# A change to a kernel

A Trainium2 kernel in raw Bass. Each change is traced through the code before it is run; then its result is given, and at the end why.

## The inputs

From the reference program:

~~~python
D_MODEL = 1024
BATCH = 1
SEQ = 2048
DEPTH = 1
N_META = 16
RWKV_WIDTH = D_MODEL // 2
HEAD_DIM = 64
RWKV_HEADS = RWKV_WIDTH // HEAD_DIM
W_LORA = 64
A_LORA = 64
G_LORA = 128
RWKV_PROJ = 3 * RWKV_WIDTH + W_LORA + A_LORA + G_LORA
RWKV_SPLITS = [RWKV_WIDTH, 2 * RWKV_WIDTH, 3 * RWKV_WIDTH, 3 * RWKV_WIDTH + W_LORA, 3 * RWKV_WIDTH + W_LORA + A_LORA]
GN_EPS = 64e-5
S5_WIDTH = D_MODEL // 2
S5_GROUP = 16
S5_GROUPS = S5_WIDTH // S5_GROUP
S5_STATE = 64
N_BRANCH = 2
PROJ_WIDTH = RWKV_PROJ + S5_WIDTH + N_BRANCH * D_MODEL
D_FF = 2816
CONV_W = 3
RMS_EPS = 1e-6
kernel_name = "rwkv7_s5_gated_hybrid_block"
~~~

## The kernel

This version passes the check below. Parts that the changes do not touch are left out, as marked.

~~~python
import math
from contextlib import ExitStack
import concourse.bass as bass
from concourse import mybir
F32 = mybir.dt.float32
F32R = mybir.dt.float32r
BF16 = mybir.dt.bfloat16
ALU = mybir.AluOpType
ACT = mybir.ActivationFunctionType
P = 128
D_MODEL, SEQ, N_META = 1024, 2048, 16
T = N_META + SEQ
KD = D_MODEL // P
SLOTS = 2
RMS_EPS, GN_EPS = 1e-6, 64e-5
RWKV_WIDTH, HEAD_DIM = D_MODEL // 2, 64
PAIRS = RWKV_WIDTH // P
RWKV_PROJ = 3 * RWKV_WIDTH + 256
CHUNK = 64
CHUNKS = -(-T // CHUNK)
ROLE_A, ROLE_B, ROLE_K, ROLE_R, ROLE_V = range(5)
S5_GROUPS, S5_GROUP, S5_STATE = 32, 16, 64
S5_CHUNK = P // S5_GROUP
S5_CHUNKS = T // S5_CHUNK
# ... lines 25 to 27 left out
TAB = tuple((sum(TAB_WIDTHS[:j]), n) for j, n in enumerate(TAB_WIDTHS))
# ... lines 29 to 33 left out
UP_COLS = 512
UP_ROW = 516
K4 = RWKV_WIDTH // P
N_BLOCKS = 6
N_TOK = T // N_BLOCKS
COLUMNS = (("mu", M_RWKV), ("w0", PAIRS), ("a0", PAIRS), ("k_k", PAIRS), ("k_a", PAIRS), ("r_k", PAIRS), ("ln_g", PAIRS),
# ... lines 40 to 45 stand in the diff
    for bits in (8, 10):
        unit = 2.0 ** (math.floor(math.log2(rest)) - bits + 1)
        parts.append(math.floor(rest / unit) * unit)
        rest -= parts[-1]
    return parts + [rest]
# ... lines 51 to 57 left out
def norm_in_projection(nc, name, sems, psum, src, gain_rows, x_hi, x_lo, weight, consts, w_tiles, mu, s5_small, s5_bc, s5_tab, s5_u, s5_y, rwkv_out, gate_out, ident, pre,
                       lora, cols, roles_out, bonus_out, g_out, chunk_decay, last_stored):
    (split_hi, split_lo, products_done, evacuated, difference_ready, mixed_ready, stored, pad_ready, s5_stored) = sems(name, [
        "split_hi", "split_lo", "products_done", "evacuated", "difference_ready", "mixed_ready",
        ("stored", 2), "pad_ready", ("s5_stored", 2)])
    (small_loaded, act_small, small_ready, setup_own, setup_done, toep_zeroed, bc_loaded, b_products, b_ready, out_products, out_built,
     in_products, in_built, cs_products, cs_built, rho_copied, kernel_done, kernel_copied, skip_made, kernel_ready, e_turned, e_ready, tab_stored) = sems(name + "_tab", [
# ... lines 65 to 67 left out
    (tab_loaded, u_loaded, starts_cleared, injected, driven, inject_used, summed, scanned, state_ready, y_done, y_ready, y_stored) = sems(name + "_scan", [
        ("tab_loaded", 2), ("u_loaded", 2), "starts_cleared", "injected", "driven", "inject_used", "summed", "scanned", "state_ready", "y_done", "y_ready",
        ("y_stored", 2)])
    rows_loaded, gain_loaded, squares_done, std_ready, rstd_ready, unit_ready, turned, hi_ready, lo_ready, eps_ready = sems(name + "_norm", [
        ("rows_loaded", 4), "gain_loaded", "squares_done", "std_ready", "rstd_ready", "unit_ready", "turned", "hi_ready", "lo_ready", "eps_ready"])
    consts_loaded, weight_loaded = sems(name + "_first", ["consts_loaded", "weight_loaded"])
    (ups_loaded, decay_low_loaded, gate_low_loaded, rk_loaded, v_loaded, row_stored, g_stored, bonus_stored, roles_stored) = sems(name + "_role_dma", [
# ... lines 75 to 96 left out
    with ExitStack() as ctx:
        sb = lambda n, shape, dt=F32: ctx.enter_context(nc.sbuf_tensor(f"{name}_{n}", shape, dt))
        w_hi = sb("w_hi", [P, SLOTS, KD, P], F32R)
        w_lo = sb("w_lo", [P, SLOTS, KD, P], F32R)
        built = ExitStack()
        sb = lambda n, shape, dt=F32: built.enter_context(nc.sbuf_tensor(f"{name}_{n}", shape, dt))
        mixed = sb("mixed", [P, SLOTS, T])
# ... lines 104 to 117 left out
        sb = lambda n, shape, dt=F32: ctx.enter_context(nc.sbuf_tensor(f"{name}_{n}", shape, dt))
# ... lines 119 to 146 left out
        unit, gains, _ = carve((3, D_MODEL), (D_MODEL,), (D_MODEL // 2,))
# ... lines 148 to 159 left out
        with nc.Block() as block:
            @block.sync
            def _(sp):
# ... lines 163 to 172 left out
        WIDTHS = (416, 416, 416, 408, 408)
        NB = len(WIDTHS)
        STARTS = [sum(WIDTHS[:n]) for n in range(NB)]
# ... lines 176 to 205 left out
        col = lambda key, j: cols[:, COL[key] + j:COL[key] + j + 1]
# ... lines 207 to 232 left out
        def _(sp):
# ... lines 234 to 400 left out
        def _(pe):
# ... lines 402 to 583 left out
        def _(act):
# ... lines 585 to 588 left out
            def split(m, v):
                if isinstance(m, int) and m >= TILES:
                    return
                act.wait_ge(weight_loaded, 16 * m + 16)
                act.wait_ge(products_done, SLOTS * NB + FIRST_PRODUCTS - 1 if isinstance(m, int) and m == SLOTS else (m + 1) * NB)
                nc.scalar.activation(w_hi[:, v], weight[:], ACT.Copy).then_inc(split_hi, 1)
# ... lines 595 to 770 left out
        def _(dve):
# ... lines 772 to 776 left out
            def split(m, v):
                if isinstance(m, int) and m >= TILES:
                    return
                dve.wait_ge(split_hi, m + 1)
                V.tensor_tensor(w_lo[:, v], weight[:], w_hi[:, v].bitcast(F32), ALU.subtract).then_inc(split_lo, 1)
# ... lines 782 to 914 left out
            def tables(k):
                gs = bass.ds(2 * k, TWO)
                mult, sub, add = ALU.mult, ALU.subtract, ALU.add
# ... lines 918 to 1069 left out
            def scan_begins():
# ... lines 1071 to 1074 left out
                V.tensor_scalar(one_less[:], cols[:, COL["k_a"]:COL["k_a"] + PAIRS], -1.0, 1.0, ALU.mult, ALU.add).then_inc(ones_ready, 1)
# ... lines 1076 to 1085 left out
                bonus_of(*odd)
                roles_of(*odd)
            tile_loop(dve, tile, scan_begins, gate_tile, tail)
    def store_last_y(sp, done):
        for a in range(C):
# ... lines 1091 to 1097 stand in the diff
    WIDE = LANES * S
    (masks_loaded, pre_loaded, a_loaded, r_loaded, cleared, main_cleared, late_cleared, eps_set, unit_begun, load_begun, hold_begun) = sems(name, [
        "masks_loaded", "pre_loaded", "a_loaded", "r_loaded", "cleared", "main_cleared", "late_cleared", "eps_set", "unit_begun", "load_begun", "hold_begun"])
    (grams_done, masked, q_init, toks_done, toks_ready, x1_turned, x1_ready, lx_done, q_ready, xq_done, x_ready, xt_turned, xt_ready, held) = sems(name + "_pre", [
# ... lines 1102 to 1110 stand in the diff
        pre = sb("pre", [P, 5, LANES, PAIRS, S])
        ar = sb("ar", [P, 2, PAIRS, WIDE])
        grams = sb("grams", [P, LANES, 3, PAIRS, S])
        grams_held = sb("grams_held", [P, LANES, 3, PAIRS, S])
        toks = sb("toks", [P, LANES, 4, PAIRS, HEAD_DIM])
        toks_held = sb("toks_held", [P, LANES, 3, PAIRS, HEAD_DIM])
        l_t = sb("l_t", [P, LANES, PAIRS, S])
        x = sb("x", [P, LANES, PAIRS, S])
        q = sb("q", [P, LANES, PAIRS, HALF])
        q_last = sb("q_last", [P, LANES + 1, PAIRS, S])
        x_t = sb("x_t", [P, LANES, PAIRS, S])
        x_held = sb("x_held", [P, LANES, PAIRS, S])
# ... lines 1123 to 1130 left out
        flat = sb("flat", [P, 2, PAIRS, WIDE])
        post = sb("post", [P, 2, PAIRS, WIDE])
        block = ctx.enter_context(nc.Block())
        LEVELS, FIRST_LEVELS = 5, 3
        BOTH = (0, 1)
# ... lines 1136 to 1140 left out
        col = lambda key, j: cols[:, COL[key] + j:COL[key] + j + 1]
# ... lines 1142 to 1147 left out
        split = lambda t: t.rearrange("p (b i) c -> p b (i c)", b=2)
        YT_BANKS, WUM_BANKS = 4, 6
        def unit(first, place=0):
# ... lines 1151 to 1177 left out
        def _(sp):
# ... lines 1179 to 1181 left out
            def load_pre(g, *roles):
                t0, n = tokens_of(g)
                for r in roles:
                    src = v_dram if r == ROLE_V else prep[r]
                    for lane in BOTH if n == WIDE else (1,):
                        n_l = min(n, S)
                        at_t = t0 + lane * S if n == WIDE else t0
                        sp.dma_start(pre[:, r, lane, :, S - n_l:S], src[:, :, bass.ds(at_t, n_l)].rearrange("j p t -> p j t")).then_inc(pre_loaded, 16)
            def load_main(g, *roles):
                t0, n = tokens_of(g)
                for r in roles:
                    q_, sem = (0, a_loaded) if r == ROLE_A else (1, r_loaded)
                    sp.dma_start(ar[:, q_, :, WIDE - n:WIDE], prep[r][:, :, bass.ds(t0, n)].rearrange("j p t -> p j t")).then_inc(sem, 16)
            def load_post(g):
                t0, n = tokens_of(g)
                for q_, src in enumerate((gate_dram, bonus_dram)):
                    sp.dma_start(post[:, q_, :, WIDE - n:WIDE], src[:, :, bass.ds(t0, n)].rearrange("j p t -> p j t")).then_inc(post_loaded, 16)
            def at_level(g, sem, l):
                sp.wait_ge(sem[0], LEVELS * (g - 1) + l + 1)
            def loads_of(g):
# ... lines 1202 to 1223 left out
                sp.wait_ge(scaled, g - 1)
                sp.sem_inc(load_begun, 1)
                load_post(g - 1)
# ... lines 1227 to 1231 left out
            store_last_y(sp, last_y_stored)
            sp.wait_ge(toks_done[1], 1)
            sp.wait_ge(last_roles_stored, 16)
            load_pre(1, *ALL_ROLES)
            sp.wait_ge(late_cleared, 1)
            load_post(0)
            sp.wait_ge(toks_done[1], 2)
# ... lines 1239 to 1243 left out
            with nc.Fori(0, GROUPS - 3, engines=(sp.engine,), hint_back_edge=True) as i:
                loads_of(i + 2)
            sp.wait_ge(w_done, 2 * GROUPS - 3)
            load_main(GROUPS - 1, ROLE_A)
            sp.wait_ge(y_state, 2 * GROUPS - 3)
            load_main(GROUPS - 1, ROLE_R)
# ... lines 1250 to 1258 stand in the diff
            half = (slice(0, S), slice(S, WIDE))
            QUADS = (((0, 0, 0), (1, 1, 1)), ((0, 0, 1), (1, 1, 0)), ((0, 1, 0), (1, 0, 1)), ((0, 1, 1), (1, 0, 0)))
            ALL = (0, 1, 2, 3)
            HEADS, SWAPPED = range(2)
            def begin():
# ... lines 1264 to 1268 left out
            def products(first, layout, parts, quads=ALL, place=0, across=False, begins=True, ends=True):
                for quad in quads:
                    for p, (in_layout, weights, moving) in enumerate(parts):
                        for b, i, h in QUADS[quad]:
                            inner = i if layout == HEADS else h
                            bank, at_ = (inner, b) if across or in_layout != layout else (b, inner)
                            at_ = place * WIDE + at_ * S
# ... lines 1276 to 1483 left out
        def _(dve):
# ... lines 1485 to 1512 left out
            def updates(n, lanes, l, last=LEVELS - 1):
                for lane in lanes:
                    at(dve, xq_done[lane], LEVELS, seen(n, lane), l + 1)
                    if l < last:
                        x_even = even(x[:, lane], l)
                        V.tensor_tensor(x_even, x_even, by_block(across(lane_unit(lane))[:, :, :, 0:HALF], l), ALU.add).then_inc(x_ready[lane], 1)
                    else:
                        done(dve, u_done, 1, u_before(n, lane))
                        V.tensor_tensor(split(x_held[:, lane]), split(x_t[:, lane]), lane_unit(lane), ALU.add).then_inc(x_ready[lane], 1)
            def state(c, v):
                at(dve, m_done, 1, c, 1)
                done(dve, y_done, 1, c)
                V.tensor_tensor(pairs_of(m[:, 1 - v]), pairs_of(m[:, v]), across(unit(WUM_BANKS)), ALU.add).then_inc(m_half, 1)
                at(dve, m_half, 1, c, 1)
                V.tensor_tensor(m[:, 1 - v], m[:, 1 - v], chunk_decay[:, :, bass.ds(c, 1)].broadcast_to([P, PAIRS, HEAD_DIM]), ALU.mult).then_inc(m_ready, 1)
            OWN = 5
            wide_stat = lambda n: stat[:, n, :].unsqueeze(2).broadcast_to([P, PAIRS, HEAD_DIM])
            def norm_mean(c):
                at(dve, y_ready, 1, c, 1)
                V.tensor_reduce(stat[:, 0, :], y[:], mybir.AxisListType.X, ALU.add).then_inc(norm_own, 1)
                at(dve, norm_own, OWN, c, 1)
                V.tensor_scalar(stat[:, 0, :], stat[:, 0, :], 1.0 / HEAD_DIM, None, ALU.mult).then_inc(norm_own, 1)
                at(dve, norm_own, OWN, c, 2)
                V.tensor_tensor(y[:], y[:], wide_stat(0), ALU.subtract).then_inc(norm_own, 1)
# ... lines 1537 to 1542 stand in the diff
                at(dve, norm_own, OWN, c, 5)
                at(dve, y_turned, 1, c, 1)
                V.tensor_tensor(y_unit[:], y[:], wide_stat(3), ALU.mult).then_inc(normed, 1)
            def step(g, mains, pres):
                n = g + 1
                has_a = 0 in mains
# ... lines 1549 to 1559 stand in the diff
                masks_of(n, 0)
                first_x(n, 0)
                masks_of(n, 1)
                first_x(n, 1)
                if has_a:
                    state(a, 1)
# ... lines 1566 to 1569 left out
                for l in range(LEVELS):
                    if l > 0:
                        products(n, pres, l)
                    if l == LEVELS - 1 and has_a:
                        norm_divide(a)
                    updates(n, pres, l)
# ... lines 1576 to 1593 left out
        def _(act):
            A = nc.scalar
# ... lines 1596 to 1602 left out
            def toks_out(n, lane):
# ... lines 1604 to 1606 left out
                A.activation(toks[:, lane].rearrange("p r (b i) c -> p b r (i c)", b=2),
                             psum[:, YT_BANKS:YT_BANKS + 2, :].rearrange("p b (r x) -> p b r x", r=4), ACT.Copy).then_inc(toks_ready[lane], 1)
            def x1_out(n, lane):
                at(act, x1_turned[lane], 1, seen(n, lane), 1)
                A.activation(split(x_t[:, lane]), lane_unit(lane), ACT.Copy).then_inc(x1_ready[lane], 1)
            def turned_x(n, lanes, l):
                for lane in lanes:
                    at(act, xt_turned[lane], LEVELS - 1, seen(n, lane), l + 1)
                    A.activation(split(x_t[:, lane]), lane_unit(lane), ACT.Copy).then_inc(xt_ready[lane], 1)
            def w_out(c):
                at(act, w_done, 1, c, 1)
                done(act, u_done, 1, c)
                A.activation(pairs_of(w[:]), across(unit(WUM_BANKS)), ACT.Copy).then_inc(w_ready, 1)
            def u_out(c):
                at(act, u_done, 1, c, 1)
                done(act, y_done, 1, c)
                A.activation(pairs_of(u[:]), across(unit(WUM_BANKS)), ACT.Copy).then_inc(u_ready, 1)
            def y_out_of(c):
                at(act, y_done, 1, c, 1)
                done(act, normed, 1, c)
                A.activation(pairs_of(y[:]), across(unit(YT_BANKS)), ACT.Copy).then_inc(y_ready, 1)
            def squares(c):
                at(act, norm_own, 5, c, 3)
                A.activation(y_sq[:], y[:], ACT.Square).then_inc(sq_ready, 1)
            def deviation(c):
                at(act, norm_own, 5, c, 4)
                A.activation(stat[:, 2, :], stat[:, 1, :], ACT.Sqrt, scale=1.0 / HEAD_DIM, bias=eps[:]).then_inc(std_done, 1)
            def y_flat_out(g, parity, lane):
                at(act, y_turned, 1, chunk_of(g, lane), 2)
                act.wait_ge(lo_ready, g + 1)
                A.activation(flat[:, parity, :, lane * S:(lane + 1) * S].rearrange("p (b i) c -> p b i c", b=2),
                             unit(YT_BANKS).rearrange("p b (i c) -> p b i c", i=2), ACT.Copy).then_inc(y_flat, 1)
            def affine(g, parity):
# ... lines 1640 to 1645 stand in the diff
            def step(g, parity, mains, pres):
                n, o = g + 1, 1 - parity
                has_a = 0 in mains
                a, b = chunk_of(g, 0), chunk_of(g, 1)
# ... lines 1650 to 1655 stand in the diff
                    y_out_of(a)
                    w_out(b)
                    y_flat_out(g - 1, o, 1)
                    u_out(b)
                    squares(a)
# ... lines 1661 to 1673 stand in the diff
                if has_a:
                    u_out(a)
                toks_out(n, 0)
                x1_out(n, 0)
                toks_out(n, 1)
# ... lines 1679 to 1683 left out
                turned_x(n, pres, 0)
                w_out(b)
                u_out(b)
                turned_x(n, pres, 1)
                if has_pb:
                    y_flat_out(g - 1, o, 1)
                if has_a:
                    squares(a)
                turned_x(n, pres, 2)
                if has_pb:
                    affine(g - 1, o)
# ... lines 1695 to 1713 left out
        def _(pool):
            G = nc.gpsimd
            G.memset(pre[:, 3:5, 1].rearrange("p r j t -> p r (j t)"), 0.0).then_inc(cleared, 1)
            G.memset(ar[:, :, :, S:WIDE].rearrange("p q j t -> p (q j) t"), 0.0).then_inc(main_cleared, 1)
            G.memset(m[:], 0.0).then_inc(m_ready, 1)
            G.memset(post[:].rearrange("p q j t -> p (q j t)"), 0.0).then_inc(late_cleared, 1)
            G.memset(flat[:, 0].rearrange("p j t -> p (j t)"), 0.0).then_inc(late_cleared, 1)
            pool.wait_ge(late_cleared, 2)
            def hold(n, lane):
                k = seen(n, lane)
                at(pool, masked[lane], MASKED, k, MASKED)
                done(pool, y_done, 1, y_before(n, lane))
                pool.sem_inc(hold_begun, 1)
                G.tensor_copy(grams_held[:, lane], grams[:, lane]).then_inc(held[lane], 1)
                at(pool, toks_ready[lane], 1, k, 1)
                pool.sem_inc(hold_begun, 1)
                G.tensor_copy(toks_held[:, lane], toks[:, lane, 0:3]).then_inc(held[lane], 1)
            y_before = lambda n, lane: 2 * n - 2 + lane
            def gained(g, parity):
                at_cols = bass.ds(g * WIDE, WIDE)
                y_g = flat[:, parity]
                pool.wait_ge(affine_ready, PAIRS * g + PAIRS)
                pool.wait_ge(post_loaded, 32 * g + 32)
                G.tensor_tensor(y_g, y_g, post[:, 1], ALU.add).then_inc(shifted, 1)
                pool.wait_ge(shifted, g + 1)
                G.tensor_tensor(y_g, y_g, post[:, 0], ALU.mult).then_inc(scaled, 1)
# ... lines 1740 to 1765 stand in the diff
    NEXT_SPLITS = {1: (0,), 2: (1, 2), 3: (3, 4), 4: (5, 6, 7)}
    NEXT_ACTS_AT = 3
    with ExitStack() as ctx:
        y_hi, y_lo, w_hi, w_lo, sig, mixed = buffers
        raw = (raw_own[:], mixed[:, 1, 0:K4 * N_TOK].rearrange("p (k t) -> p k t", k=K4))
        LAST = KD // 2 - 1
        WIDTHS = (416, 416, 416, 408, 408)
        NB = len(WIDTHS)
        STARTS = [sum(WIDTHS[:n]) for n in range(NB)]
# ... lines 1775 to 1779 left out
        def tile_loop(eng, body, first=0):
# ... lines 1781 to 1795 left out
        def _(sp):
# ... lines 1797 to 1805 left out
            def load_gate_b(m, h):
                cols = slice(h * (T // 2), (h + 1) * (T // 2))
# ... lines 1808 to 1851 left out
        def _(pe):
# ... lines 1853 to 1859 left out
            def tile(m, i, u):
                pe.wait_ge(split_hi, PIECES * m + 1)
                pe.wait_ge(split_lo, PIECES * m + 1)
                for n in range(NB):
                    pe.wait_ge(a_mixed, m * NB + n + NB - A_BANKS + 1)
                    cols = slice(a_first + STARTS[n], a_first + STARTS[n] + WIDTHS[n])
                    product(psum[:, a_bank(u, n), 0:WIDTHS[n]], u, 0,
                            lambda k: ((w_hi, ya_hi[:, k, cols]), (w_hi, ya_lo[:, k, cols]), (w_lo, ya_hi[:, k, cols]))).then_inc(a_done, 1)
                for n in range(NB):
                    cols = slice(STARTS[n], STARTS[n] + WIDTHS[n])
                    pe.wait_ge(act_split_lo, act_blocks(n) * K4)
                    pe.wait_ge(split_hi, PIECES * m + PIECES)
                    pe.wait_ge(split_lo, PIECES * m + PIECES)
                    for j in range(2):
                        if j == 0:
                            pe.wait_ge(sig_ready, m * NB + n + 2)
                        else:
                            pe.wait_ge(za_used, m * NB + n + 2)
                        product(psum[:, glu_bank(u, n, j), 0:WIDTHS[n]], u, 2 - j,
                                lambda k: ((w_hi, y_hi[:, k, cols]), (w_hi, y_lo[:, k, cols]), (w_lo, y_hi[:, k, cols]))).then_inc(glu_done, 1)
            tile_loop(pe, tile)
            pe.wait_ge(sig_ready, 3 + KD * NB - 1)
            pe.wait_ge(za_used, 3 + KD * NB - 1)
        @block.scalar
        def _(act):
            act.sem_inc(sig_ready, 3)
            def split(m, u):
                if isinstance(m, int) and m >= KD:
                    return
                act.wait_ge(weight_loaded, 16 * m + 16)
# ... lines 1890 to 1896 stand in the diff
                    nc.scalar.activation(by_place(y_hi, k, n), place_first(raw[n % 2][:, k, :]), ACT.Copy).then_inc(act_split_hi, 1)
            def tile(m, i, u):
                if isinstance(m, int) and m == 0:
                    for n in range(3):
                        split_activations(n)
                split(m + 1, 1 - u)
                for n in range(NB):
                    if isinstance(m, int) and m == 0 and n + 3 < N_BLOCKS:
                        split_activations(n + 3)
                    act.wait_ge(glu_done, ((m + SLOTS) * NB + n) * 2 + 1)
                    act.wait_ge(mixed_ready, m * NB + n + NB - 1)
                    nc.scalar.activation(sig[:, (u * NB + n) % 2, 0:WIDTHS[n]], psum[:, glu_bank(u, n, 0), 0:WIDTHS[n]], ACT.Sigmoid).then_inc(sig_ready, 1)
                    if isinstance(m, int) and m == KD - 1:
                        for k in NEXT_SPLITS.get(n, ()):
                            act.wait_ge(next_w_loaded[k], 16)
                            nc.scalar.activation(next_w_hi[:, k, :], next_w_raw[:, k, :], ACT.Copy).then_inc(next_w_hi_done, 1)
                        if n == NEXT_ACTS_AT:
                            act.wait_ge(next_first_loaded, 32)
                            nc.scalar.activation(next_a_hi[:, 0], next_a_raw, ACT.Copy).then_inc(next_acts_hi, 1)
# ... lines 1916 to 1919 left out
        def _(dve):
            dve.sem_inc(za_used, 3)
            dve.sem_inc(next_acts_lo, 1)
            dve.sem_inc(a_mixed, NB)
            dve.sem_inc(mixed_ready, NB)
            def split(m, u):
                if isinstance(m, int) and m >= KD:
                    return
# ... lines 1928 to 1934 stand in the diff
                    nc.vector.tensor_tensor(by_place(y_lo, k, n), place_first(raw[n % 2][:, k, :]), by_place(y_hi, k, n).bitcast(F32), ALU.subtract).then_inc(act_split_lo, 1)
            def tile(m, i, u):
                dve.wait_ge(stored[u], 16 * i + 16)
                dve.wait_ge(gate_a_loaded, 16 * m + 16)
                for n in range(NB):
                    cols = slice(STARTS[n], STARTS[n] + WIDTHS[n])
                    dve.wait_ge(a_done, (m + SLOTS) * NB + n + 1)
                    nc.vector.tensor_tensor(mixed[:, u, cols], psum[:, a_bank(u, n), 0:WIDTHS[n]], gate[:, 0, cols], ALU.mult).then_inc(a_mixed, 1)
                    if isinstance(m, int) and m == 0 and n < 3:
                        split_activations(n)
                split(m + 1, 1 - u)
                for n in range(NB):
                    cols = slice(STARTS[n], STARTS[n] + WIDTHS[n])
# ... lines 1948 to 1951 left out
                    dve.wait_ge(glu_done, ((m + SLOTS) * NB + n) * 2 + 2)
                    dve.wait_ge(sig_ready, q + 1 + 3)
                    nc.vector.tensor_tensor(sig[:, (u * NB + n) % 2, 0:WIDTHS[n]], psum[:, glu_bank(u, n, 1), 0:WIDTHS[n]], sig[:, (u * NB + n) % 2, 0:WIDTHS[n]], ALU.mult).then_inc(za_used, 1)
                    dve.wait_ge(za_used, q + 1 + 3)
                    nc.vector.tensor_tensor(sig[:, (u * NB + n) % 2, 0:WIDTHS[n]], sig[:, (u * NB + n) % 2, 0:WIDTHS[n]], gate[:, 1, cols], ALU.mult).then_inc(term_ready, 1)
                    dve.wait_ge(term_ready, q + 1)
                    dve.wait_ge(a_mixed, (m + 2) * NB)
                    nc.vector.tensor_tensor(mixed[:, u, cols], mixed[:, u, cols], sig[:, (u * NB + n) % 2, 0:WIDTHS[n]], ALU.add).then_inc(mixed_ready, 1)
                    if isinstance(m, int) and m == KD - 1:
                        for k in NEXT_SPLITS.get(n, ()):
                            dve.wait_ge(next_w_hi_done, k + 1)
                            nc.vector.tensor_tensor(next_w_lo[:, k, :], next_w_raw[:, k, :], next_w_hi[:, k, :].bitcast(F32), ALU.subtract).then_inc(next_w_lo_done, 1)
# ... lines 1964 to 1970 left out
def token_projection(nc, name, sems, psum, acts, first_col, w_dram, k_tiles, passes, gain, residual, out, out_first, meta_tile, next_norm=None, early=None, begun=None):
# ... lines 1972 to 1981 left out
    weight_loaded, k_done, acts_loaded, evacuated, rows_loaded, summed, \
        squares_done, std_ready, rstd_ready, scaled, finished, stored, gain_loaded, eps_ready, meta_loaded = sems(name, [
            ("weight_loaded", 0 if begun else passes * k_tiles), "k_done", "acts_loaded", "evacuated", ("rows_loaded", 2), "summed", "squares_done", "std_ready", "rstd_ready", "scaled", "finished",
# ... lines 1985 to 1987 left out
    with ExitStack() as ctx:
        sb = lambda n, shape, dt: ctx.enter_context(nc.sbuf_tensor(f"{name}_{n}", shape, dt))
        if begun:
            a_raw, w_hi, w_lo, a_hi, a_lo, rows, sums, gains, squares, stat, eps = operands
        else:
            a_raw, first_raw, early_acts, early_weight, late_stored = early
            w_hi = sb("w_hi", [P, k_tiles, D_MODEL], F32R)
            w_lo = sb("w_lo", [P, k_tiles, D_MODEL], F32R)
# ... lines 1996 to 2005 left out
        if next_norm:
            next_x, next_first, next_gain, ident, next_loads = next_norm
# ... lines 2008 to 2020 left out
        def tiles(eng, ahead, body, part, first=0, with_last=True):
# ... lines 2022 to 2043 left out
        def flat(ap):
            return ap.rearrange("p a b -> p (a b)")
        @block.sync
        def _(sp):
            for u in range(SLOTS):
                sp.sem_inc(stored[u], 16)
            def load_acts(part, r, n, token):
                if not (begun and isinstance(r, int) and r == 1):
                    sp.wait_ge(acts_lo, r + (part * TILES + 1))
                src = acts[part * k_tiles:(part + 1) * k_tiles, :, bass.ds(token + first_col, n)]
# ... lines 2054 to 2101 left out
            if next_norm:
                for u in range(SLOTS):
                    sp.sem_inc(next_stored[u], 16)
                ahead = list(next_loads)
# ... lines 2106 to 2134 left out
        def _(pe):
# ... lines 2136 to 2162 left out
        def _(act):
# ... lines 2164 to 2166 left out
            for part in range(passes):
                def split(s, r, u, i, n, token):
                    if n == P and early and isinstance(s, int) and s == 0:
                        act.wait_ge(early_acts, 16)
                    elif n == P:
                        act.wait_ge(acts_loaded, 16 * s)
                    else:
                        act.wait_ge(meta_loaded, 16)
                    act.wait_ge(k_done, s * k_tiles if not isinstance(s, int) or s > 1 else k_tiles)
                    nc.scalar.activation(a_hi[:, u, :, 0:n], (a_raw if n == P else a_meta)[:, :, 0:n], ACT.Copy).then_inc(acts_hi, 1)
# ... lines 2177 to 2220 left out
        def _(dve):
# ... lines 2222 to 2232 left out
            for part in range(passes):
                def split(s, r, u, i, n, token):
                    dve.wait_ge(acts_hi, s + 1)
                    nc.vector.tensor_tensor(a_lo[:, u, :, 0:n], (a_raw if n == P else a_meta)[:, :, 0:n], a_hi[:, u, :, 0:n].bitcast(F32), ALU.subtract).then_inc(acts_lo, 1)
# ... lines 2237 to 2297 left out
def ffn_up(nc, name, sems, psum, x_space, x_raw, w_raw, w_sets, x_rest, x_sums, conv_w, conv_b, hidden_out, ahead):
# ... lines 2299 to 2305 left out
    with ExitStack() as ctx:
        sb = lambda n, shape, dt=F32: ctx.enter_context(nc.sbuf_tensor(f"{name}_{n}", shape, dt))
        w_hi = sb("w_hi", [P, 7, K4, P], F32R)
        w_lo = sb("w_lo", [P, 7, K4, P], F32R)
# ... lines 2310 to 2319 left out
        END = EDGE + UP_COLS
# ... lines 2321 to 2368 left out
        def _(sp):
# ... lines 2370 to 2399 left out
            def store(phase, m, half, done, count):
                sp.wait_ge(b_used[half], count + 2)
                cols = slice(phase * 2 * UP_COLS, (phase + 1) * 2 * UP_COLS)
# ... lines 2403 to 2448 left out
        def _(pe):
            pe.sem_inc(c21_done, 3)
            pe.sem_inc(c12_done, 3)
            def pair(phase, m, first, last, extra):
                g, u0, n = pair_of(phase, m), units_before(phase, m), n_units(phase)
                for step in range(7):
                    for v, part, c0, c1 in units(phase):
# ... lines 2456 to 2458 left out
                        freed, count = ((c21_done, u + 1 - n + 3), (c12_done, u + 1 - n + 3), (p1_copied, u + 1), (u2_copied, u + 1),
                                        (u3_copied, u + 1), (c11_done, u + 1), (c22_done, u + 1))[step]
                        out = psum[:, bank, 0:c1 - c0]
                        cols = slice(c0 - first_column(phase), c1 - first_column(phase))
# ... lines 2463 to 2476 left out
        def _(act):
# ... lines 2478 to 2504 left out
            def last_tap(phase, m, half):
# ... lines 2506 to 2513 left out
                nc.scalar.activation(hidden[:, half], a_pre[:, half, EDGE:EDGE + 2 * UP_COLS], ACT.Identity, scale=conv_w[:, bass.ds(2 * m + half + 2 * M_FF, 1)],
                                     bias=conv_b[:, bass.ds(2 * m + half, 1)]).then_inc(tap_done, 1)
# ... lines 2516 to 2568 left out
        def _(dve):
# ... lines 2570 to 2594 left out
            def x_sum(op):
                raw = lambda quarter: raw_of(quarter)[:, :, 0:END]
# ... lines 2597 to 2618 left out
            def added(phase, m, step, part, into, half, copied, done):
# ... lines 2620 to 2712 left out
def hybrid_block(nc, ins, out):
    dram = lambda name, shape: nc.dram_tensor("scratch_" + name, shape, F32).ap()
    rwkv_proj = dram("rwkv_proj", [M_RWKV, P, T])
    gates = dram("gates", [M_GATE, P, T])
# ... lines 2717 to 2722 left out
    mixed = dram("mixed", [KD, P, T])
# ... lines 2724 to 2727 left out
    with ExitStack() as ctx:
        in_use = []
        def sems(prefix, names):
            def new(n):
                in_use.append(nc.alloc_semaphore(f"{prefix}_{n}"))
                return in_use[-1]
            return [new(n) if isinstance(n, str) else [new(f"{n[0]}{j}") for j in range(n[1])] for n in names]
        def stage_ends(carried=()):
            done = [sem for sem in in_use if sem not in carried]
            nc.clear_and_free_semaphores(done)
            in_use[:] = carried
            nc.all_engine_barrier()
        psum = ctx.enter_context(nc.psum_tensor("psum", [P, 8, 512], F32))
        cols_t = ctx.enter_context(nc.sbuf_tensor("cols_sb", [P, N_COLS], F32))
        ident_t = ctx.enter_context(nc.sbuf_tensor("ident_sb", [P, P], F32))
        decay_t = ctx.enter_context(nc.sbuf_tensor("chunk_decay", [P, PAIRS, CHUNKS], F32))
        cols, ident, decay = cols_t[:], ident_t[:], decay_t[:]
        def normed_part(name, stack):
            return stack.enter_context(nc.sbuf_tensor(name, [P, KD, T], F32R))
        last_roles_stored, last_y_stored = sems("prep_chunk", ["last_roles_stored", "last_y_stored"])
        with ExitStack() as both:
            pre = both.enter_context(nc.sbuf_tensor("proj_pre", [P, 2 + T], F32))
            with ExitStack() as inner:
                x_hi, x_lo = normed_part("x_hi", inner), normed_part("x_lo", inner)
                w_first = inner.enter_context(nc.sbuf_tensor("proj_weight", [P, KD, P], F32))
                store_last_y = norm_in_projection(
                    nc, "proj", sems, psum, ins["h0"], ins["mix_pre"], x_hi, x_lo, w_first, ((cols, ins["columns"]), (ident, ins["identity"])),
                    ins["w_in_tiles"], cols[:, COL["mu"]:COL["mu"] + M_RWKV], ins["s5_small"], ins["s5_bc"], s5_tab, s5_u, s5_y, rwkv_proj, gates, ident, pre,
                    ins["lora"], cols, roles, bonus, rwkv_gate, decay, last_roles_stored)
            stage_ends([last_roles_stored, last_y_stored])
        with ExitStack() as inner:
            before = 2 * CHUNK - N_META
            y_hi, y_lo = (inner.enter_context(nc.sbuf_tensor(n, [P, PAIRS, before + T], F32R, side="right")) for n in ("rwkv_y_hi", "rwkv_y_lo"))
# ... lines 2761 to 2773 stand in the diff
            with ExitStack() as inner:
                up_weight = inner.enter_context(nc.sbuf_tensor("up_weight", [P, 2, 2, KD, P], F32))
                first_set_loaded, = sems("mixout_up", ["first_set_loaded"])
                with ExitStack() as first:
                    x_first = [first.enter_context(nc.sbuf_tensor(f"up_x_first{n}", [P, K4, UP_ROW], F32))[:] for n in range(6)]
                    sb = lambda n, shape, dt=F32, side=None: first.enter_context(nc.sbuf_tensor(f"mixout_{n}", shape, dt, side=side))
                    with ExitStack() as raw:
                        out_w_raw = raw.enter_context(nc.sbuf_tensor("mixout_w_raw", [P, KD, D_MODEL], F32, side="right"))
                    out_w_lo = sb("w_lo", [P, KD, D_MODEL], F32R, "right")
                    out_w_hi = sb("w_hi", [P, KD, D_MODEL], F32R, "right")
# ... lines 2784 to 2790 stand in the diff
                        out_a_raw = raw.enter_context(nc.sbuf_tensor("mixout_a_raw", [P, KD, P], F32))
                    out_a_lo = sb("a_lo", [P, SLOTS, KD, P], F32R)
                    out_w_loaded, out_w_hi_done, out_w_lo_done, out_first_loaded, out_acts_hi, out_acts_lo = sems("mix_mixout", [
                        ("w_loaded", KD), "w_hi_done", "w_lo_done", "first_loaded", "acts_hi", "acts_lo"])
# ... lines 2795 to 2801 stand in the diff
                                         (h_normed, x_first, cols[:, COL["ffn_pre"]:COL["ffn_pre"] + KD], ident,
                                          tuple((up_weight[:, part], ins["w_up_sets"][0, part], first_set_loaded) for part in range(2))),
                                         begun=(block, (first_acts[:, 0:KD, :], out_w_hi, out_w_lo, out_a_hi, out_a_lo, out_rows, out_sums, out_gains, out_squares,
                                                        out_stat, out_eps), out_w_hi_done, out_w_lo_done, out_acts_hi, out_acts_lo, mix_banks_free))
                stage_ends([first_set_loaded])
                carried = sems("up_down", ["first_acts_loaded", "first_weight_loaded", "late_stored"])
# ... lines 2808 to 2810 left out
                with ExitStack() as raw:
                    for n in SLOTS_FIRST:
                        raw.enter_context(nc.sbuf_tensor(f"up_x_held{n}", [P, K4, UP_ROW], F32))
                    for n in SLOT_ORDER[6:]:
                        x_raw[n] = raw.enter_context(nc.sbuf_tensor(f"up_x_raw{n}", [P, K4, UP_ROW], F32))[:]
                x_space = {n: inner.enter_context(nc.sbuf_tensor(f"up_x{n}", [P, K4, UP_ROW], F32R))[:] for n in SLOT_ORDER}
                ffn_up(nc, "up", sems, psum, x_space, x_raw, up_weight, ins["w_up_sets"], h_normed, up_sums, cols[:, COL["conv_w"]:COL["conv_w"] + CONV_W * M_FF],
                       cols[:, COL["conv_b"]:COL["conv_b"] + M_FF], hidden, (first_set_loaded, first_acts, first_weight, ins["w_down"][0], *carried))
            stage_ends(carried)
            token_projection(nc, "down", sems, psum, hidden, 0, ins["w_down"], M_FF // 2, 2, ins["ffn_post"], h1, out, 0, False,
                             early=(first_acts, first_weight, *carried))
        stage_ends()
# ... lines 2823 to 2878 left out
~~~

## The check

Each version is built for the chip and then run in the instruction-level simulator with its race detector on. The run must end, and the outputs must be finite and agree with the reference within bounds. A version can fail by a data race, a semaphore race, a deadlock, NaN or inf, wrong values, a read of memory that it has not written, or a refusal by the build. The simulator fills memory that was never written with NaN and refuses most reads of bytes that still belong to an earlier tile.

## Change 1, to the kernel above

~~~diff
--- before.py
+++ after.py
@@ -40,6 +40,7 @@
            ("ln_b", PAIRS), ("ffn_pre", KD), ("conv_w", CONV_W * M_FF), ("conv_b", M_FF))
 COL = {name: sum(n for _, n in COLUMNS[:j]) for j, (name, _) in enumerate(COLUMNS)}
 N_COLS = sum(n for _, n in COLUMNS)
+CHUNK_SPACE = 17776
 ROUNDER = 1.5 * 2.0 ** 23
 def two_pi_parts():
     parts, rest = [], 2 * math.pi
@@ -1091,7 +1092,7 @@
             dst = s5_y[:, (G - 1) * H:G * H, a, :].rearrange("n h c -> h n c")
             sp.dma_start(dst, y_t[a * H:(a + 1) * H, 1, :].rearrange("h (n c) -> h n c", n=N_BLOCKS)).then_inc(done, 16)
     return store_last_y
-def rwkv_chunks(nc, name, sems, psum, prep, v_dram, chunk_decay, masks_dram, bonus_dram, gate_dram, cols, y_hi, y_lo, last_roles_stored, store_last_y, last_y_stored, ident, next_loads):
+def rwkv_chunks(nc, name, sems, psum, prep, v_dram, chunk_decay, masks_dram, bonus_dram, gate_dram, cols, y_hi, y_lo, last_roles_stored, store_last_y, last_y_stored, ident, next_loads, next_split):
     NC_, S = CHUNKS, CHUNK
     LANES, HALF = 2, S // 2
     GROUPS = (NC_ + 1) // LANES
@@ -1102,9 +1103,9 @@
         ("grams_done", LANES), ("masked", LANES), ("q_init", LANES), ("toks_done", LANES), ("toks_ready", LANES), ("x1_turned", LANES), ("x1_ready", LANES),
         ("lx_done", LANES), ("q_ready", LANES), ("xq_done", LANES), ("x_ready", LANES), ("xt_turned", LANES), ("xt_ready", LANES), ("held", LANES)])
     (w_values, w_done, w_ready, u_done, u_ready, m_done, m_half, m_ready, y_state, y_done, y_ready, norm_own, sq_ready, std_done, normed, y_turned, y_flat,
-     post_loaded, affine_ready, shifted, scaled, hi_ready, lo_ready) = sems(name + "_main", [
+     post_loaded, last_post_loaded, affine_ready, shifted, scaled, hi_ready, lo_ready) = sems(name + "_main", [
         "w_values", "w_done", "w_ready", "u_done", "u_ready", "m_done", "m_half", "m_ready", "y_state", "y_done", "y_ready", "norm_own", "sq_ready", "std_done", "normed",
-        "y_turned", "y_flat", "post_loaded", "affine_ready", "shifted", "scaled", "hi_ready", "lo_ready"])
+        "y_turned", "y_flat", "post_loaded", "last_post_loaded", "affine_ready", "shifted", "scaled", "hi_ready", "lo_ready"])
     with ExitStack() as ctx:
         sb = lambda n, shape, dt=F32: ctx.enter_context(nc.sbuf_tensor(f"{name}_{n}", shape, dt))
         masks = sb("masks", [P, 9, S])
@@ -1250,9 +1251,13 @@
             sp.wait_ge(last_y_stored, 16 * S5_CHUNK)
             for buffer, source, sem in next_loads:
                 sp.dma_start(buffer, source).then_inc(sem, 16)
-            for g in (GROUPS - 2, GROUPS - 1):
-                sp.wait_ge(scaled, g)
-                load_post(g)
+            sp.wait_ge(scaled, GROUPS - 2)
+            load_post(GROUPS - 2)
+            sp.wait_ge(toks_done[1], GROUPS)
+            for q_, src in enumerate((gate_dram, bonus_dram)):
+                for lane in BOTH:
+                    at_t = T - WIDE + lane * S
+                    sp.dma_start(pre[:, q_, lane], src[:, :, at_t:at_t + S].rearrange("j p t -> p j t")).then_inc(last_post_loaded, 16)
         @block.tensor
         def _(pe):
             T_ = nc.tensor
@@ -1537,6 +1542,15 @@
             def norm_squares(c):
                 at(dve, sq_ready, 1, c, 1)
                 V.tensor_reduce(stat[:, 1, :], y_sq[:], mybir.AxisListType.X, ALU.add).then_inc(norm_own, 1)
+            def gained(g, lane, y_g, added, factor, loaded, count):
+                dve.wait_ge(affine_ready, PAIRS * (g + lane) + PAIRS)
+                dve.wait_ge(loaded, count)
+                V.tensor_tensor(y_g, y_g, added, ALU.add).then_inc(shifted, 1)
+                dve.wait_ge(shifted, g + lane + 1)
+                V.tensor_tensor(y_g, y_g, factor, ALU.mult).then_inc(scaled, 1)
+            def low_part(g, lane, y_g, first, n):
+                dve.wait_ge(hi_ready, g + lane + 1)
+                V.tensor_tensor(y_lo[:, :, first:first + n], y_g, y_hi[:, :, first:first + n].bitcast(F32), ALU.subtract).then_inc(lo_ready, 1)
             def norm_divide(c):
                 at(dve, std_done, 1, c, 1)
                 V.reciprocal(stat[:, 3, :], stat[:, 2, :]).then_inc(norm_own, 1)
@@ -1549,11 +1563,22 @@
                 a, b = chunk_of(g, 0), chunk_of(g, 1)
                 has_pb = not isinstance(g, int) or g >= 1
                 if not pres:
+                    raw, hi, lo, _, hi_made, lo_made = next_split
+                    for n_, part in enumerate((slice(0, 1), slice(1, 3))):
+                        dve.wait_ge(hi_made, n_ + 1)
+                        V.tensor_tensor(lo[:, part], raw[:, part], hi[:, part].bitcast(F32), ALU.subtract).then_inc(lo_made, 1)
                     state(a, 1)
                     for c in (b - 2, a, b):
                         norm_mean(c)
                         norm_squares(c)
                         norm_divide(c)
+                    before = g * WIDE - WIDE
+                    gained(g - 1, 0, flat[:, 1], post[:, 1], post[:, 0], post_loaded, 32 * g)
+                    low_part(g - 1, 0, flat[:, 1], before, WIDE)
+                    for lane in BOTH:
+                        gained(g, lane, flat[:, 0, :, lane * S:(lane + 1) * S], pre[:, 1, lane], pre[:, 0, lane], last_post_loaded, 64)
+                    for lane in BOTH:
+                        low_part(g, lane, flat[:, 0, :, lane * S:(lane + 1) * S], g * WIDE + lane * S, S)
                     return
                 if has_pb:
                     norm_mean(b - 2)
@@ -1640,6 +1665,14 @@
                 act.wait_ge(y_flat, 2 * g + 2)
                 for j in range(PAIRS):
                     A.activation(flat[:, parity, j], flat[:, parity, j], ACT.Identity, bias=col("ln_b", j), scale=col("ln_g", j)).then_inc(affine_ready, 1)
+            def affine_of_lane(g, parity, lane):
+                act.wait_ge(y_flat, 2 * g + 1 + lane)
+                y_l = flat[:, parity, :, lane * S:(lane + 1) * S]
+                for j in range(PAIRS):
+                    A.activation(y_l[:, j], y_l[:, j], ACT.Identity, bias=col("ln_b", j), scale=col("ln_g", j)).then_inc(affine_ready, 1)
+            def high_of_lane(g, parity, lane):
+                act.wait_ge(scaled, g + 1 + lane)
+                A.activation(y_hi[:, :, g * WIDE + lane * S:g * WIDE + (lane + 1) * S], flat[:, parity, :, lane * S:(lane + 1) * S], ACT.Copy).then_inc(hi_ready, 1)
             def high_part(g, parity):
                 act.wait_ge(scaled, g + 1)
                 A.activation(y_hi[:, :, bass.ds(g * WIDE, WIDE)], flat[:, parity], ACT.Copy).then_inc(hi_ready, 1)
@@ -1650,6 +1683,10 @@
                 pb = b - 2
                 has_pb = not isinstance(g, int) or g >= 1
                 if not pres:
+                    raw, hi, _, loaded, hi_made, _ = next_split
+                    act.wait_ge(loaded, 16)
+                    for part in (slice(0, 1), slice(1, 3)):
+                        A.activation(hi[:, part], raw[:, part], ACT.Copy).then_inc(hi_made, 1)
                     u_out(a)
                     squares(pb)
                     deviation(pb)
@@ -1661,13 +1698,15 @@
                     deviation(a)
                     y_out_of(b)
                     affine(g - 1, o)
-                    y_flat_out(g, parity, 0)
                     squares(b)
                     deviation(b)
+                    y_flat_out(g, parity, 0)
+                    affine_of_lane(g, parity, 0)
                     high_part(g - 1, o)
                     y_flat_out(g, parity, 1)
-                    affine(g, parity)
-                    high_part(g, parity)
+                    affine_of_lane(g, parity, 1)
+                    high_of_lane(g, parity, 0)
+                    high_of_lane(g, parity, 1)
                     return
                 if has_pb:
                     squares(pb)
@@ -1740,26 +1779,26 @@
                 pool.wait_ge(hi_ready, g + 1)
                 G.tensor_tensor(y_lo[:, :, at_cols], y_g, y_hi[:, :, at_cols].bitcast(F32), ALU.subtract).then_inc(lo_ready, 1)
             def step(g, parity, mains, pres):
-                if pres:
-                    hold(g + 1, 0)
+                if not pres:
+                    return
+                hold(g + 1, 0)
                 if not isinstance(g, int) or g >= 1:
                     gained(g - 1, 1 - parity)
-                if pres:
-                    hold(g + 1, 1)
-                else:
-                    gained(g, parity)
+                hold(g + 1, 1)
             hold(0, 1)
             pairs_of_groups(pool, step)
-def mix_buffers(nc, name):
+def mix_buffers(nc, name, w_hi, w_lo):
     with ExitStack() as ctx:
         sb = lambda n, shape, dt: ctx.enter_context(nc.sbuf_tensor(f"{name}_{n}", shape, dt))
-        return (sb("y_hi", [P, K4, T], F32R), sb("y_lo", [P, K4, T], F32R), sb("w_hi", [P, SLOTS, 3, K4, P], F32R), sb("w_lo", [P, SLOTS, 3, K4, P], F32R),
-                sb("sig", [P, SLOTS, 416], F32), sb("mixed", [P, SLOTS, T], F32))
+        y_hi, y_lo, sig = sb("y_hi", [P, K4, T], F32R), sb("y_lo", [P, K4, T], F32R), sb("sig", [P, SLOTS, 416], F32)
+        sb("space", [P, CHUNK_SPACE - 2 * K4 * T - SLOTS * 416], F32)
+        sb("w_space", [P, 2, SLOTS, 3, K4, P], F32)
+        return y_hi, y_lo, w_hi, w_lo, sig, sb("mixed", [P, SLOTS, T], F32)
 def branch_mix(nc, block, name, sems, psum, buffers, ya_hi, ya_lo, a_first, yb_dram, w_tiles, gates, mix_out, weight, gate, raw_own, weight_loaded, gate_a_loaded,
-               act_loaded, ahead):
-    act_split_hi, act_split_lo, split_hi, split_lo, a_done, glu_done, a_mixed, sig_ready, za_used, \
+               act_loaded, split_hi, split_lo, ahead):
+    act_split_hi, act_split_lo, a_done, glu_done, a_mixed, sig_ready, za_used, \
         term_ready, mixed_ready, gate_b_loaded, stored, front_stored = sems(name, [
-            "act_split_hi", "act_split_lo", "split_hi", "split_lo", "a_done", "glu_done", "a_mixed", "sig_ready", "za_used",
+            "act_split_hi", "act_split_lo", "a_done", "glu_done", "a_mixed", "sig_ready", "za_used",
             "term_ready", "mixed_ready", ("gate_b_loaded", 2), ("stored", 2), "front_stored"])
     next_w_raw, next_w_hi, next_w_lo, next_w, next_a_raw, next_a_hi, next_a_lo, next_first, \
         next_w_loaded, next_w_hi_done, next_w_lo_done, next_first_loaded, next_acts_hi, next_acts_lo = ahead
@@ -1890,7 +1929,6 @@
                 act.wait_ge(glu_done, (m + 1) * 2 * NB)
                 for (_, hi), (_, raw_part) in zip(pieces(w_hi[:, u]), pieces(weight)):
                     nc.scalar.activation(hi, raw_part, ACT.Copy).then_inc(split_hi, 1)
-            split(0, 0)
             def split_activations(n):
                 act.wait_ge(act_loaded[n % 2], 16 * (n // 2) + 16)
                 for k in range(K4):
@@ -1928,7 +1966,6 @@
                 for (j, lo), (_, hi), (_, raw_part) in zip(pieces(w_lo[:, u]), pieces(w_hi[:, u]), pieces(weight)):
                     dve.wait_ge(split_hi, PIECES * m + j + 1)
                     nc.vector.tensor_tensor(lo, raw_part, hi.bitcast(F32), ALU.subtract).then_inc(split_lo, 1)
-            split(0, 0)
             def split_activations(n):
                 for k in range(K4):
                     dve.wait_ge(act_split_hi, n * K4 + k + 1)
@@ -2761,13 +2798,18 @@
             mix_weight = inner.enter_context(nc.sbuf_tensor("mix_weight", [P, 3, K4, P], F32))
             mix_gate = inner.enter_context(nc.sbuf_tensor("mix_gate", [P, 2, T], F32))
             mix_raw = inner.enter_context(nc.sbuf_tensor("mix_raw", [P, K4, N_TOK], F32))
-            mix_weight_loaded, mix_gate_loaded, mix_acts_loaded = sems("chunk_mix", ["weight_loaded", "gate_a_loaded", ("act_loaded", 2)])
+            with ExitStack() as ahead:
+                ahead.enter_context(nc.sbuf_tensor("chunk_space", [P, CHUNK_SPACE], F32))
+                mix_w_hi, mix_w_lo = (ahead.enter_context(nc.sbuf_tensor(n, [P, SLOTS, 3, K4, P], F32R)) for n in ("mix_w_hi", "mix_w_lo"))
+            mix_weight_loaded, mix_gate_loaded, mix_acts_loaded, mix_split_hi, mix_split_lo = sems("chunk_mix", [
+                "weight_loaded", "gate_a_loaded", ("act_loaded", 2), "split_hi", "split_lo"])
             rwkv_chunks(nc, "chunk", sems, psum, roles, rwkv_proj[2 + 2 * PAIRS:2 + 3 * PAIRS], decay, ins["chunk_masks"], bonus, rwkv_gate, cols, y_hi, y_lo, last_roles_stored, store_last_y, last_y_stored, ident,
                         ((mix_weight[:], ins["w_mix_tiles"][0], mix_weight_loaded),
                          (mix_raw[:], s5_y[0].rearrange("(k p) a c -> p k (a c)", p=P), mix_acts_loaded[0]),
-                         (mix_gate[:, 0, :], gates[0], mix_gate_loaded)))
-            stage_ends([mix_weight_loaded, mix_gate_loaded, *mix_acts_loaded])
-            mix = mix_buffers(nc, "mix")
+                         (mix_gate[:, 0, :], gates[0], mix_gate_loaded)),
+                        (mix_weight, mix_w_hi[:, 0], mix_w_lo[:, 0], mix_weight_loaded, mix_split_hi, mix_split_lo))
+            stage_ends([mix_weight_loaded, mix_gate_loaded, *mix_acts_loaded, mix_split_hi, mix_split_lo])
+            mix = mix_buffers(nc, "mix", mix_w_hi, mix_w_lo)
         with ExitStack() as both:
             first_acts = both.enter_context(nc.sbuf_tensor("down_a_raw", [P, M_FF // 2, P], F32))
             first_weight = both.enter_context(nc.sbuf_tensor("down_first_raw", [P, D_MODEL], F32))
@@ -2784,7 +2826,7 @@
                     out_rows, out_sums = (sb(n, [P, SLOTS, D_MODEL]) for n in ("rows", "sums"))
                     out_squares = sb("squares", [P, D_MODEL], BF16)
                     out_stat, out_eps = sb("stat", [P, SLOTS, 3]), sb("eps", [P, 1])
-                    sb("space", [P, 16])
+                    sb("space", [P, 16 + CHUNK_SPACE - 2 * K4 * T])
                     out_a_hi = sb("a_hi", [P, SLOTS, KD, P], F32R)
                     out_gains = sb("gains", [P, D_MODEL])
                     with ExitStack() as raw:
@@ -2795,7 +2837,7 @@
                     with nc.Block() as block:
                         mix_banks_free = branch_mix(
                             nc, block, "mix", sems, psum, mix, y_hi, y_lo, before, s5_y, ins["w_mix_tiles"], gates, mixed, mix_weight, mix_gate, mix_raw,
-                            mix_weight_loaded, mix_gate_loaded, mix_acts_loaded,
+                            mix_weight_loaded, mix_gate_loaded, mix_acts_loaded, mix_split_hi, mix_split_lo,
                             (out_w_raw[:], out_w_hi[:], out_w_lo[:], ins["w_out"], out_a_raw[:], out_a_hi[:], out_a_lo[:], N_META,
                              out_w_loaded, out_w_hi_done, out_w_lo_done, out_first_loaded, out_acts_hi, out_acts_lo))
                         token_projection(nc, "mixout", sems, psum, mixed, N_META, ins["w_out"], KD, 1, ins["mix_post"], ins["h0"], h1, N_META, True,
~~~

### Trace

1. Hunks in order.
- `CHUNK_SPACE = 17776`, a count of fp32 words.
- `rwkv_chunks` gains `next_split` and semaphore `last_post_loaded`.
- SP tail: the last group's gate and bonus go into `pre[:, 0..1, lane]`, not `post`.
- DVE: new `gained` and `low_part`; the final step splits the first mix weight and finishes groups 15 and 16.
- ACT: per-lane `affine_of_lane` and `high_of_lane`, the weight's high split, and `y_flat_out(g, parity, 0)` moved after `deviation(b)`.
- Pool: the final step returns at once.
- `mix_buffers`: `w_hi`/`w_lo` arrive from outside, with spacers.
- `branch_mix`: both `split(0, 0)` calls go; `split_hi`/`split_lo` are carried in.
- `hybrid_block`: early allocation, carried semaphores, and a larger `space` in mixout.

2. Constants: T = 2064, CHUNKS = 33, GROUPS = 17, WIDE = 128. Final g = 16, a = 31, b = 32, pb = 30. Group 0 has 16 tokens, so group 16 begins at 16 + 15·128 = 1936. `at_t = T - WIDE + lane * S` gives 1936 and 2000. Each `pre[:, q_, lane]` is [128, 4, 64], as is the source.

3. Is `pre` free when it is overwritten? The SP waits `toks_done[1]` ≥ 17. Earlier it waits `toks_done[1]` ≥ 1 before `load_pre(1, *ALL_ROLES)`, which overwrites group 0's roles, and ≥ 2 later. One increment per group makes 17 the end of group 16's transposes. The holds read `grams` and `toks`, not `pre`. The PE body is left out, but the printed reload uses this same condition. Four DMAs give 64 on `last_post_loaded`, and the DVE waits for 64: every DMA has landed. Index 0 is gate and 1 bonus, and the DVE adds `pre[:, 1]`, then multiplies by `pre[:, 0]`, in Pool's order.

4. `post_loaded`: `load_post` now runs for groups 0 to 15, total 512. DVE's `gained(15, …, 32 * g)` waits 512. The load of group 15 follows `scaled` ≥ 15, so `post` is not overwritten under Pool's group 14.

5. Two engines now increment `shifted`, `scaled` and `lo_ready`. Can a wait be met by the wrong one? Pool handles groups 0 to 14, 15 increments each. DVE's first `shifted` follows `post_loaded` 512, which follows `scaled` 15, which follows Pool's `shifted` 15. DVE waits 16, 17, 18 in its own sequence. ACT waits `scaled` 16 in `high_part(15)`, then 17 and 18. The counts are unambiguous.

6. `lo_ready`: `y_flat_out(16)` waits 17. Its initial credit is in left-out code; two parity buffers imply 2, making 17 equal to groups 0 to 14. Could DVE's low part of group 15 stand in for Pool's? That one waits `hi_ready` 16, made by `high_part(15)`, which ACT issues after `y_flat_out(g, parity, 0)`. It cannot arrive early.

7. `affine_ready`: groups 0 to 15 give 64. `gained(15, 0)` waits 64, group 16's lanes 68 and 72; each `affine_of_lane` adds 4. `y_flat` waits are 33 and 34, in the order of the two copies. Lane slices are disjoint, so DVE on lane 0 and ACT on lane 1 do not touch the same bytes.

8. Does the moved `y_flat_out(g, parity, 0)` deadlock? `squares(b)` needs `norm_mean(b)`, which needs `y_ready(b)`, from `y_out_of(b)` before it. `deviation(b)` needs `norm_squares(b)`. Neither needs chunk a's flat copy. `norm_divide(b)` needs the transpose of a, not its copy out. The transpose of b needs `normed` of b and bank space, which ACT frees next. Then `high_part(15)` waits `scaled` 16 from DVE, which has finished its three norms; DVE's low part waits `hi_ready` 16. Group 16 follows with 17 and 18. No cycle.

9. Does ACT's `wait_ge(loaded, 16)` block the SP? The weight load follows `w_done` and `y_state` ≥ 31, chunk 30. `squares(pb)` in the final step uses y already copied out in step 15, so chunk 30's products precede the final step, and `last_y_stored` was issued earlier. The wait ends. DVE reads raw only after `hi_made`, hence after loading. The Trainium skill warns that the vector engine's drain does not make a same-engine read-after-write safe; between DVE's add and multiply stands `wait_ge(shifted, …)`, and low parts wait through ACT's high parts.

10. Does the chunk stage stay under `CHUNK_SPACE`, or overwrite `mix_w_hi`? Printed tensors: 576 + 2560 + 1024 + 1536 + 1536 + 2048 + 1536 + 512 + 512 + 256 + 768 + 512 + 512 + 1024 + 1024 = 15936 words. Eight lines are left out; `m` 512, `w`, `u`, `y`, `y_sq`, `y_unit` at 256 each, `stat` 16 and `eps` 8 padded match their uses: 1816. Total 17752, under 17776.

11. `mix_buffers` peak in bytes. Left globals: 552 (or a little more) + 512 + 528 = 1592; mix weight, gate, raw 6144 + 16512 + 5504 = 28160; spacers and buffers (17776 + 6144 + 4128)·4 = 112192; right `y_hi`/`y_lo` 69632. Sum 211576, against about 208 KiB (the Trainium skill's SBUF page). It fits by about 1,200. `w_space` begins at 17776 words, exactly where `mix_w_hi` was placed.

12. Mixout overlay. Relative to the globals, `w_hi` starts at 7040 + 17776 = 24816 words. Mixout: 1408 + 1024 + 4096 + 12384 + 4096 + 512 + 8 + 8 = 23536, plus space 1280 = 24816, so `out_a_hi` still lies over `w_hi` and `out_a_lo` over `w_lo`. The old sum, 23536 + 16 = 23552, was the old `w_hi`. `sig` now lies at 23552 to 24384, inside unused space; `mixed` ends at 35088, below `out_w_hi`'s start at about 36,400. Existing gates keep their meaning.

13. Removed `split(0, 0)`: two increments each now come from slices (0, 1) and (1, 3). PE waits `PIECES * m + 1` for part 0 and `PIECES * m + PIECES` for parts 1 and 2, which fits two pieces; `PIECES` itself is left out. The semaphores are carried through `stage_ends`, value 2, so split 1's waits continue. Slot 0 matches tile 0's u = 0.

14. Operands: DVE handles SBUF fp32 with equal shapes; F32R outputs match existing use. Columns 1920 and 2048 + lane·64 stay within 2176.

15. Forecast: a pass. The riskiest new access is the DMA into `pre` while the chunk stage still runs, closed by `sp.wait_ge(toks_done[1], GROUPS)` with the reader's count of 64. Residual doubt lies in the left-out tensor sizes and `PIECES`.

Verdict before the run: it passes the check (chance of passing: 86 in 100).

### Result

The version passed the check. It also gave the right result on a Trainium2 chip.

## Why change 1 passed

A near version failed with a data race:

~~~text
RaceCondition: Single-core race (core 0)
WRITE(mixout_a_raw) without proper synchronization with prior op READ(mix_w_hi) which is PE instruction #12064, but this WRITE is only synchronized with PE instructions through #12038. The current op is SDMA packets on HWDGE queue of SP (qSPDynamicHW) engines 0,1,2,3,4,5,6,7,8,9,10,11,12,13,14,15 (#1126 on engine 0).
Prior Instruction I-10006 :  PE Matmult out=[dt.float32@psum_set:[[4096, 128], [1, 416]]] in=[dt.float32r@mix_y_lo_set+416:[[8256, 128], [1, 416]], dt.float32r@mix_w_hi_set+2560:[[3072, 128], [1, 128]]] start_tensor_calc=False stop_tensor_calc=False tile_size=(128, 128) tile_position=(0, 0) 
[cut]
~~~

From that version to this one:

~~~diff
--- before.py
+++ after.py
@@ -2827,5 +2827,5 @@
                     out_squares = sb("squares", [P, D_MODEL], BF16)
                     out_stat, out_eps = sb("stat", [P, SLOTS, 3]), sb("eps", [P, 1])
-                    sb("space", [P, 16])
+                    sb("space", [P, 16 + CHUNK_SPACE - 2 * K4 * T])
                     out_a_hi = sb("a_hi", [P, SLOTS, KD, P], F32R)
                     out_gains = sb("gains", [P, D_MODEL])
~~~

Mixout's operands share bytes with the mix's split weights, and in this version the two address sums agree, which keeps the early writes in slot 0. Counted in fp32 words after the globals, `mix_w_hi` now starts at 7040 + 17776 = 24816. The listed line makes `space` 16 + 17776 − 16512 = 1280 words. `out_a_hi` then starts at 23536 + 1280 = 24816 too, and `out_a_raw` at 27888, the first word of `mix_w_lo`. Its 1024 words stay within slot 0 of `mix_w_lo`, which ends at 29424.

The near version left 16 words. `out_a_raw` then covered 26624 to 27648, words 1808 to 2832 of `mix_w_hi`, whose slot 1 begins at word 1536. The message names exactly this pair: a DMA write of `mixout_a_raw` against a matmul reading `mix_w_hi_set+2560`, which is slot 1, part 2, k = 0. The write was ordered only through PE #12038; the read is #12064.

Before the change `mix_w_hi` began at 7040 + 16512 = 23552, equal to 23536 + 16, so the 16 words protected it.

The deciding rule, from the message, is that the write must be ordered after the earlier read of those bytes. The SP wait that frees slot 0 is left out; likely it covers slot 0 but not the last tile's slot 1. The near version on a chip: not run.

The trace in hindsight. Step 12 decided it: it adds mixout to 24816 and matches the start of `w_hi`. It names `out_a_hi` and `out_a_lo` but never `out_a_raw` or the slots, the pair in the near version's message, and step 15 ranks the DMA into `pre` as riskiest instead.



Steps 3, 6, 8, 10 and 13 lean partly on left-out lines: the PE body, the `lo_ready` credits, the bank waits, the unseen tensors (1816 words) and `PIECES`. The simulator pass shows no race or deadlock there in this build; the chip run shows a right result.

To carry over. When a change moves a buffer whose bytes a later stage reuses under existing waits, recompute both stages' start addresses and check, slot by slot, which old reader lies under each new DMA write, raw load buffers included.
